# A change to a kernel

A Trainium2 kernel in Tile. Each change is traced through the code before it is run; then its result is given, and at the end why.

## The inputs

From the reference program:

~~~python
D_MODEL = 1024
BATCH = 1
SEQ = 128
DEPTH = 1
DEC_BATCH = 1
DEC_SEQ = 1024
PAST_LEN = 128
GRID_W = 64
HEAD_DIM = 64
N_HEADS = 4
ATTN_W = N_HEADS * 2 * HEAD_DIM
LRU_W = D_MODEL // 4
LRU_BLOCKS = 4
LRU_BW = LRU_W // LRU_BLOCKS
CONV_W = 4
FOURIER_W = D_MODEL // 4
FOURIER_GROUPS = 4
FOURIER_GW = FOURIER_W // FOURIER_GROUPS
MIX_W = ATTN_W + LRU_W + FOURIER_W
IN_W = 3 * ATTN_W + 2 * LRU_W + FOURIER_W
FFN_HIDDEN = -(-8 * D_MODEL // (3 * 256)) * 256
ROPE_BASE = 10000.0
RG_C = 8.0
Q_BLOCK = 128
EPS = 1e-6
kernel_name = "hybrid_diff_lru_fourier_prefix_dit_step"
_drawn_inputs = setup_inputs
def setup_inputs(seed: int = 0) -> dict:
    key = jax.random.key(seed)
    ks = jax.random.split(key, 26)
    f32 = jnp.float32
    D = D_MODEL
    def nrm(k, shape, s=1.0):
        return jax.random.normal(k, shape, f32) * s
    a_c = jax.random.uniform(ks[23], (DEPTH, 2, LRU_W), f32, minval=0.9, maxval=0.999)
    s = a_c ** (1.0 / RG_C)
    lru_lambda = jnp.log(s) - jnp.log1p(-s)
    return {
        'x_prompt': nrm(ks[0], (BATCH, SEQ, D)),
        'x_sample': nrm(ks[1], (DEC_BATCH, DEC_SEQ, D)),
        'cache_k': nrm(ks[2], (DEC_BATCH, DEPTH, PAST_LEN, N_HEADS, 2, HEAD_DIM)),
        'cache_v': nrm(ks[3], (DEC_BATCH, DEPTH, PAST_LEN, N_HEADS, 2 * HEAD_DIM)),
        'state_lru': nrm(ks[4], (DEC_BATCH, DEPTH, 2, LRU_W), 0.5),
        'c': nrm(ks[5], (DEC_BATCH, D)),
        'c_ctx': nrm(ks[6], (D,)),
        'w_mod': nrm(ks[7], (DEPTH, D, 6 * D), 0.5 * D ** -0.5),
        'b_mod': nrm(ks[8], (DEPTH, 6 * D), 0.01),
        'g_pre_mix': 1.0 + nrm(ks[9], (DEPTH, D), 0.05),
        'g_post_mix': 1.0 + nrm(ks[10], (DEPTH, D), 0.05),
        'g_pre_ffn': 1.0 + nrm(ks[11], (DEPTH, D), 0.05),
        'g_post_ffn': 1.0 + nrm(ks[12], (DEPTH, D), 0.05),
        'w_in': nrm(ks[13], (DEPTH, D, IN_W), D ** -0.5),
        'w_out': nrm(ks[14], (DEPTH, MIX_W, D), MIX_W ** -0.5),
        'w_lambda': nrm(ks[15], (DEPTH, 4, HEAD_DIM), 0.1),
        'g_subln': 1.0 + nrm(ks[16], (DEPTH, 2 * HEAD_DIM), 0.05),
        'conv_w': nrm(ks[17], (DEPTH, CONV_W, LRU_W), CONV_W ** -0.5),
        'conv_b': nrm(ks[18], (DEPTH, LRU_W), 0.01),
        'lru_wa': nrm(ks[19], (DEPTH, 2, LRU_BLOCKS, LRU_BW, LRU_BW), LRU_BW ** -0.5),
        'lru_ba': nrm(ks[20], (DEPTH, 2, LRU_W), 0.01),
        'lru_wx': nrm(ks[21], (DEPTH, 2, LRU_BLOCKS, LRU_BW, LRU_BW), LRU_BW ** -0.5),
        'lru_bx': nrm(ks[22], (DEPTH, 2, LRU_W), 0.01),
        'lru_lambda': lru_lambda,
        'w_gate_up': nrm(ks[24], (DEPTH, D, 2 * FFN_HIDDEN), D ** -0.5),
        'w_down': nrm(ks[25], (DEPTH, FFN_HIDDEN, D), FFN_HIDDEN ** -0.5),
    }
def setup_inputs(seed=0):
    import zlib
    import numpy as np
    out = dict(_drawn_inputs(seed))
    spreads = {}
    factors = {'cache_k': 6.989,
     'cache_v': 5.817,
     'state_lru': 4.466,
     'g_post_mix': 3.618,
     'g_pre_ffn': 2.936,
     'g_post_ffn': 4.088,
     'w_lambda': 2.893,
     'g_subln': 6.435,
     'lru_ba': 46.308,
     'lru_bx': 8.0}
    for name, (base, spread) in spreads.items():
        noise = np.random.default_rng([zlib.crc32(name.encode()), seed]).standard_normal(out[name].shape)
        drawn = base * np.exp(spread * noise) if base else spread * noise
        out[name] = __import__('jax').numpy.asarray(drawn.astype(out[name].dtype))
    for name, factor in factors.items():
        out[name] = (out[name] * factor).astype(out[name].dtype)
    return out
~~~

## The kernel

This version passes the check below. Parts that the changes do not touch are left out, as marked.

~~~python
import math
from collections import deque
import numpy as np
import concourse.bass as bass
import concourse.tile as tile
from concourse import mybir
F32 = mybir.dt.float32
F32R = mybir.dt.float32r
AF = mybir.ActivationFunctionType
OP = mybir.AluOpType
AX = mybir.AxisListType
PSUM = bass.MemoryType.PSUM
P = 128
D = 1024
NL = 1024
NP = 128
T = NL + NP
NT = T // P
KT = D // P
CW = 384
NCH = T // CW
HID = 2816
NJ = HID // P
# ... lines 24 to 30 left out
UNITS = [("xf", 0, 0), ("xf", 1, 0), ("k", 0, 0), ("k", 0, 1), ("k", 1, 0), ("k", 1, 1),
         ("q", 0, 0), ("q", 0, 1), ("xr", 0, 0), ("gr", 0, 0), ("xr", 1, 0), ("gr", 1, 0),
         ("q", 1, 0), ("q", 1, 1)]
_BASE = {"xr": 1536, "gr": 1792, "xf": 2048}
# ... lines 35 to 43 left out
def _tables():
# ... lines 45 to 49 left out
    t["dft_l"] = cs.reshape(2, 4, P, 512).transpose(2, 0, 1, 3)
# ... lines 51 to 53 left out
    for b in range(2):
        s = slice(b * 64, b * 64 + 64)
# ... lines 56 to 68 left out
    ang = (rc[:, None, :] * inv[None, :, None]).astype(f32).reshape(32, NL)
# ... lines 70 to 73 left out
def _layout(inp):
    a = {k: np.asarray(v) for k, v in inp.items()}
    o = {}
    o["x"] = np.concatenate([a["x_sample"][0], a["x_prompt"][0]], 0)
    r = np.arange(P)
    cols = []
    for kind, u, p in UNITS:
        if kind in _BASE:
            cols.append(_BASE[kind] + u * P + r)
        else:
            cols.append((512 if kind == "k" else 0) + (4 * u + r // 32) * 64
                        + ((r % 32) // 16) * 32 + p * 16 + r % 16)
    w = a["w_in"][0]
    wu = w[:, np.concatenate(cols)].reshape(KT, P, 14, P).transpose(2, 1, 0, 3)
# ... lines 88 to 95 stand in the diff
    o["w_mod1"] = wm[:, 2048:]
    col = lambda v: v.reshape(-1, P).T
    vec = [col(a["b_mod"][0]), col(a["g_pre_mix"][0]), col(a["g_post_mix"][0]),
           col(a["g_pre_ffn"][0]), col(a["g_post_ffn"][0]), col(a["g_subln"][0]),
           a["conv_w"][0].reshape(4, 2, P).transpose(2, 1, 0).reshape(P, 8),
           col(a["conv_b"][0]), col(a["lru_ba"][0]), col(a["lru_bx"][0]),
           col(a["lru_lambda"][0]), col(a["state_lru"][0, 0]),
           np.stack([a["c"][0].reshape(KT, P), a["c_ctx"].reshape(KT, P)], 2)
           .transpose(1, 0, 2).reshape(P, 16)]
    o["vec"] = np.concatenate(vec, 1)
    bd = np.zeros((P, 2, 2, 2, P), np.float32)
    for gi, n in enumerate(("lru_wa", "lru_wx")):
        for u in range(2):
            for b in range(2):
                s = slice(b * 64, b * 64 + 64)
                bd[s, :, gi, u, s] = a[n][0, :, 2 * u + b].transpose(1, 0, 2)
    o["lru_w"] = bd
    ck = a["cache_k"][0, 0].reshape(P, 8, 2, 2, 16).transpose(3, 2, 4, 1, 0).reshape(64, 8, P)
    o["cache_kt"] = np.concatenate([ck, ck], 0)
    o["cache_v"] = a["cache_v"][0, 0].reshape(P, 512)
    o["w_lambda"] = a["w_lambda"][0].reshape(1, 256)
# ... lines 117 to 119 left out
_OUTS = {"y": (T, D), "new_k": (P, 512), "new_v": (P, 512), "new_h": (2, 256)}
def _body(tc, nc, A):
    PE, ACT, DVE, POOL, SP = nc.tensor, nc.scalar, nc.vector, nc.gpsimd, nc.sync
    def pool(name, bufs=1, side="left", space=None, **kw):
        if space is not None:
            kw["space"] = space
        return tc.alloc_tile_pool(name=name, bufs=bufs, side=side, **kw)
# ... lines 127 to 129 left out
    def copy(eng, out, in_):
        if eng is ACT:
            ACT.activation(out, in_, AF.Copy)
        else:
            eng.tensor_copy(out, in_)
    def lo(out, x, hi, eng=DVE):
        eng.tensor_tensor(out, x, hi.bitcast(F32), op=OP.subtract)
    def rstd(out, ssq, n, eps_ap=None):
        POOL.tensor_scalar(out, ssq, 1.0 / n, EPS if eps_ap is None else eps_ap,
                           op0=OP.mult, op1=OP.add)
        POOL.tensor_tensor(out, out, mhalf[:, :out.shape[1]], op=OP.pow)
    def mm3(out, wh, wl, xh, xl, first, last):
        PE.matmul(out, wh, xl, start=first, stop=False)
        PE.matmul(out, wh, xh, start=False, stop=False)
        PE.matmul(out, wl, xh, start=False, stop=last)
    QH = tc.dram_tile([512, T], F32, name="QH")
    QL = tc.dram_tile([512, T], F32, name="QL")
    KH = tc.dram_tile([512, T], F32, name="KH")
    KL = tc.dram_tile([512, T], F32, name="KL")
    VS = tc.dram_tile([T, 512], F32, name="VS")
# ... lines 150 to 155 stand in the diff
    ident = cp.tile([P, P], F32, name="ident")
    mhalf = cp.tile([P, 16], F32, name="mhalf")
    M = cp.tile([P, 2, 48], F32, name="M")
    S1 = cp.tile([P, 2, KT], F32, name="S1")
    S2 = cp.tile([P, 2, KT], F32, name="S2")
    nlam = cp.tile([P, 1], F32, name="nlam")
    gsub = cp.tile([P, 1], F32, name="gsub")
    cm = cp.tile([P, KT, 32], F32, name="cm")
    V = {k: vec[:, s:e] for k, (s, e) in _V.items()}
    hp = pool("h")
    hh = hp.tile([P, KT, T], F32R, name="hh")
    hl = hp.tile([P, KT, T], F32R, name="hl")
    wp = pool("win")
    st = pool("startup")
    fw = pool("xf", side="right")
    xft = [fw.tile([P, T], F32, name=f"xft{u}") for u in range(2)]
    mm = pool("mm", bufs=2, space=PSUM)
    ax = pool("aux", bufs=1, space=PSUM, side="right")
# ... lines 174 to 176 left out
    def load_x(t):
        n, i = divmod(t, 3)
        if i == 0:
            xch[n] = st.tile([P, 3, D], F32, name=f"x{n}", tag="x", bufs=4)
        xts[t] = xch[n][:, i]
        SP.dma_start(xts[t], A["x"][t * P:(t + 1) * P])
    def load_raw(i):
        raws[i] = wp.tile([P, D], F32, name=f"raw{i}", tag="raw", bufs=2)
        SP.dma_start(raws[i], A["w_in_u"][i])
    def split_w(i):
        w = wp.tile([P, 2, KT, P], F32R, name=f"w{i}", tag="w", bufs=4)
        r = raws.pop(i).rearrange("p (k c) -> p k c", c=P)
        copy(ACT, w[:, 0], r)
        lo(w[:, 1], r, w[:, 0])
        wsl[i] = w
    def mod_mm(bank, w, k):
        n = w.shape[1] // 4
# ... lines 194 to 196 left out
    def mod_rows(bank, pl, name, w):
        rows = pl.tile([P, 512], F32, name=f"rows{name}", tag="rows", bufs=1)
        copy(DVE, rows[:, :w], bank[:, :w])
        return rows
    def mod_cols(rows, name, c0, w, tag):
# ... lines 202 to 206 left out
        cs = slice(c0 // P, c0 // P + 4 * nb)
        bm = V["b_mod"][:, cs].rearrange("p (j b) -> p j b", b=nb)
        for r in range(2):
            DVE.tensor_tensor(M[:, r, cs].rearrange("p (j b) -> p j b", b=nb),
                              bv[:, :, :, r], bm, op=OP.add)
    LD, LM = 3, 1
    SP.dma_start(vec, A["vec"])
    SP.dma_start(ident, A["ident"])
    POOL.memset(mhalf, -0.5)
    POOL.memset(cm, 0.0)
    ACT.activation(cm[:, :, 0:2], V["cond"].rearrange("p (k r) -> p k r", r=2), AF.Silu)
    wm = {}
    def load_wm0(s):
        for q in range(4):
            t = wm[s, q] = st.tile([P, 2, 2, 256], F32, name=f"wm{s}{q}", tag="wm", bufs=6)
            SP.dma_start(t.rearrange("p k g c -> p (k g c)"),
                         A["w_mod0"][s, :, D * q:D * (q + 1)])
# ... lines 224 to 232 left out
    ssx = st.tile([P, NT], F32, name="ssx")
    rsx = st.tile([P, NT], F32, name="rsx")
    junk = hh[:, KT - 1, 0:D]
    def norm_x(t):
        c = slice(t, t + 1)
        ACT.activation(junk, xts[t], AF.Square, accum_out=ssx[:, c])
        rstd(rsx[:, c], ssx[:, c], D)
        DVE.tensor_scalar(xts[t], xts[t], rsx[:, c], None, op0=OP.mult)
    def turn_x(n, k0, k1, eng):
# ... lines 242 to 246 left out
        if k0 == 0:
            xT[n] = st.tile([P, KT, CW], F32, name=f"xT{n}", tag="x", bufs=4)
        copy(eng, xT[n][:, k0:k1], b[:, :k1 - k0, :CW])
    def modulate(n, k):
        u = st.tile([P, CW], F32, name=f"u{n}_{k}", tag="u", bufs=3)
        c0 = n * CW
        for a, b, r in ([(0, CW, 0)] if n < 2 else [(0, 256, 0), (256, CW, 1)]):
            s, h = S1[:, r, k:k + 1], M[:, r, k:k + 1]
            x = xT[n][:, k, a:b]
            ACT.activation(hh[:, k, c0 + a:c0 + b], x, AF.Identity, scale=s, bias=h)
            DVE.tensor_scalar(u[:, a:b], x, s, h, op0=OP.mult, op1=OP.add)
        lo(hl[:, k, c0:c0 + CW], u, hh[:, k, c0:c0 + CW], POOL if (n + 2 * k) % 6 == 1 else DVE)
    rows0 = {}
    def mod0_mm(s):
        bank = aux(f"mod0{s}", "a")
        for k in range(KT):
            w = wm.pop((s, k // 2)) if k % 2 else wm[s, k // 2]
# ... lines 264 to 268 left out
        copy(DVE, rows0[s], bank[:, :P])
    def mod0_cols(s):
        bt = aux(f"modt0{s}", "b")
        PE.transpose(bt[:, :P], rows0.pop(s), ident)
        ks = slice(2 * s, 2 * s + 2)
        v = lambda x: x.rearrange("p (g k) -> p g k", g=2)[:, :, ks]
        bv = bt[:, :P].rearrange("p (g j q) -> p g j q", g=2, j=2)
        for r in range(2):
            DVE.tensor_tensor(v(M[:, r, 0:16]), bv[:, :, :, r], v(V["b_mod"][:, 0:16]), op=OP.add)
            DVE.scalar_tensor_tensor(S1[:, r, ks], M[:, r, 8 + 2 * s:10 + 2 * s], 1.0,
                                     V["g_pre_mix"][:, ks], op0=OP.add, op1=OP.mult)
# ... lines 280 to 300 left out
    for i, (n, k) in enumerate(steps):
        if i + LD < len(steps):
            modulate(*steps[i + LD])
        for u in range(2):
            mm3(psu[u][:, n, :CW], wsl[u][:, 0, k], wsl[u][:, 1, k],
                hh[:, k, n * CW:(n + 1) * CW], hl[:, k, n * CW:(n + 1) * CW],
# ... lines 307 to 319 left out
    src = A["w_lambda"]
    SP.dma_start(wl.rearrange("p a b -> p (a b)"),
                 bass.AP(tensor=src.tensor, offset=src.offset, ap=[[0, P], [1, 256]]))
    pr = st.tile([P, 2, 64], F32, name="pr")
    for i in range(2):
        DVE.tensor_tensor(pr[:, i], wl[:, 2 * i], wl[:, 2 * i + 1], op=OP.mult)
    dt = st.tile([P, 2], F32, name="dt")
    DVE.tensor_reduce(dt, pr, axis=AX.X, op=OP.add)
    ACT.activation(dt, dt, AF.Exp)
    DVE.tensor_tensor(nlam, dt[:, 1:2], dt[:, 0:1], op=OP.subtract)
    DVE.tensor_scalar(nlam, nlam, LI, None, op0=OP.subtract)
    DVE.tensor_scalar(gsub, V["g_subln"], 1.0 - LI, None, op0=OP.mult)
    def mod_gen(mb):
        w = {}
        def load(i):
            s, k = divmod(i, KT)
            w[i] = mb.tile([P, D], F32, name=f"wmb{i}", tag="wmb", bufs=3)
            SP.dma_start(w[i], A["w_mod1"][k * P:(k + 1) * P, s * D:(s + 1) * D])
        for i in range(2):
            load(i)
        for _ in range(4):
            yield
        for s in range(4):
            bank = aux(f"modb{s}", "b")
            for k in range(KT):
# ... lines 345 to 347 left out
                mod_mm(bank, w.pop(i), k)
# ... lines 349 to 351 left out
            mod_cols(rows, f"b{s}", 2048 + s * D, 256, "b")
            yield
        for r in range(2):
            DVE.scalar_tensor_tensor(S2[:, r], M[:, r, 32:40], 1.0, V["g_pre_ffn"],
                                     op0=OP.add, op1=OP.mult)
        DVE.tensor_scalar(S2, S2, math.sqrt(D), None, op0=OP.mult)
        gt = mb.tile([P, 2, 2, KT], F32, name="gt")
        for g, (kk, n) in enumerate(((16, "g_post_mix"), (40, "g_post_ffn"))):
# ... lines 360 to 370 left out
    def store_mix(stage, k, src, parts=3):
# ... lines 372 to 397 left out
        for _ in range(5):
# ... lines 399 to 460 left out
    def lru_consts(f):
# ... lines 462 to 464 left out
        tmp = f.tile([P, 4], F32, name="sptmp")
        ACT.activation(tmp, V["lam"], AF.Exp, scale=-1.0)
        ACT.activation(tmp, tmp, AF.Ln, bias=1.0)
# ... lines 468 to 473 left out
        while not all(n in lru for n in names):
            yield 0.3
    def lru_gates(f, lw):
        for u in range(2):
# ... lines 478 to 492 left out
            for d in range(2):
# ... lines 494 to 498 left out
                for gi, (dst, bn) in enumerate(((i_, "bx"), (r, "ba"))):
                    for n in range(3):
# ... lines 501 to 503 left out
                        ACT.activation(dst[:, n * LCH:(n + 1) * LCH], b[:, :LCH], AF.Sigmoid,
                                       bias=V[bn][:, cc])
# ... lines 506 to 591 left out
    class Queue:
        def __init__(self, wait):
            self.wait, self.ready, self.items = wait, 0.0, deque()
        def step(self):
            while self.items:
                try:
                    return next(self.items[0]) or self.wait
# ... lines 599 to 615 left out
        while any(q.items for q in ql):
            tick(1.0)
    P_ = {}
    def evac(i, ps):
        kind, u, p = UNITS[i]
        src = ps[:, :, :CW]
# ... lines 622 to 676 left out
            r = wp.tile([P, 4, 256], F32, name=f"vr{half}{q}", tag="raw", bufs=2)
# ... lines 678 to 682 left out
    for i in range(2, NU):
        ps = mm.tile([P, 3, 512], F32, name=f"pu{i}", tag="mm")
# ... lines 685 to 700 left out
        v = kv.tile([P, 10, P], F32, name=f"av{h}", tag="av", bufs=2)
        hs = slice(h * P, (h + 1) * P)
        for half, src in ((0, KH), (1, KL)):
# ... lines 704 to 714 left out
    def load_q(h, c):
        q = kv.tile([P, 2, 2, CW], F32R, name=f"qs{h}{c}", tag="qs", bufs=2)
        hs = slice(h * P, (h + 1) * P)
        for half, (s0, s1) in ((0, (QH, QL)), (1, (QL, QH))):
            ps_ = slice(64 * half, 64 * half + 64)
            for st_, src in ((0, s0), (1, s1)):
                s = src[hs].rearrange("(m d) t -> d m t", m=2)
                rdma(SP, q[ps_, st_], s[:, :, c * CW:(c + 1) * CW])
        qsl[h, c] = q
    ckh = {}
    def cache_hi(h):
        ckh[h] = kv.tile([P, 2, P], F32R, name=f"ckh{h}", tag="ckh", bufs=1)
        copy(ACT, ckh[h], heads[h][2])
    def cache_lo(h):
        ks, v, ck = heads[h]
        copy(DVE, ks[0:64, :, NL:NL + P], ckh[h][0:64].bitcast(F32))
        lo(ks[64:128, :, NL:NL + P], ck[64:128], ckh[h][64:128])
    mm.release()
    vp = pool("vps", bufs=6, space=PSUM, reuse_waits="tile")
    load_v(1)
    def v_tile(half, t, b):
        cs = slice(256 * half, 256 * half + 256)
        ts_ = slice(t * P, (t + 1) * P)
        b = b[:, :256]
        for k in range(KT):
            mm3(b, hh[:, k, ts_], hl[:, k, ts_], vw[half][0][:, k], vw[half][1][:, k],
                k == 0, k == KT - 1)
            yield k
        if half:
            vs = vst[:, t % 8]
        else:
            vs = (kq["nk"][:, 256 * (t % 2):256 * (t % 2) + 256] if t % 4 > 1 else
                  wp.tile([P, D], F32, name=f"vs{t}", tag="raw", bufs=2)[:, :256])
        copy(ACT, vs, b)
        SP.dma_start(VS[ts_, cs], vs)
        if t == NT - 1:
            SP.dma_start(A["new_v"][:, cs], vs)
    for t in range(NT):
# ... lines 753 to 757 left out
    P_["lru"].release()
    P_["res"].release()
    P_["kq"].release()
    vp.release()
    kv = pool("kv", side="right", reuse_waits="tile")
    aw = pool("aw", side="right")
    sc = pool("sc", bufs=2, space=PSUM, reuse_waits="tile")
    vst = wp.tile([P, 8, 256], F32, name="vst", tag="w", bufs=4)
    def v_second():
        for t in range(NT):
            yield from v_tile(1, t, aux(f"v1{t}", "ab"[t % 2]))
    vgen = v_second()
    def v_steps(n):
        for _ in range(n):
            next(vgen, None)
    def load_wo(k):
        wor[k] = al.tile([P, D], F32, name=f"wor{k}", tag="wor", bufs=2)
        SP.dma_start(wor[k], A["w_out"][k * P:(k + 1) * P])
    def split_wo(k, n):
        c = slice(512 * n, 512 * n + 512)
        copy(ACT, woh[:, k, c], wor[k][:, c])
    def split_wo_lo(k, n):
        c = slice(512 * n, 512 * n + 512)
        lo(wol[:, k, c], wor[k][:, c], woh[:, k, c])
    LEAD, VS1, VS2, VS3, V1, V2 = 3, 3, 2, 3, 8, 44
    units = [(h, t) for h in range(NH) for t in range(NT)]
    N = len(units)
    U = {}
    def scores(n, m, part=(0, 3)):
        h, t = units[n]
        ks = heads[h][0]
        c, i = divmod(t, 3)
        q = qsl[h, c]
        lat = t < 8
        w, nb, k0 = (CW, 3, 0) if lat else (P, 1, NL + P)
# ... lines 793 to 804 left out
        DVE.tensor_reduce(nm, s, axis=AX.XY, op=OP.max, negate=True)
        U[n]["s", m] = (s, nm, nb * w)
    def expo(n, m):
# ... lines 808 to 810 left out
        ACT.activation(p[:, :w].rearrange("p (n c) -> p n c", n=s.shape[1]), s, AF.Exp,
                       bias=nm, accum_out=ss)
        U[n]["p", m] = (p, ss)
    def coef(n):
# ... lines 815 to 817 left out
        DVE.scalar_tensor_tensor(c, c, nlam, d["p", 0][1], op0=OP.mult, op1=OP.mult)
        d["c"] = c
    def weights(n, eng):
# ... lines 821 to 824 left out
        if eng is DVE:
            DVE.scalar_tensor_tensor(w[:, :nk], p1, d["c"], p0, op0=OP.mult, op1=OP.add)
        else:
            POOL.tensor_scalar(w[:, :nk], p1, d["c"], 1.0, op0=OP.mult, op1=OP.mult)
            POOL.tensor_tensor(w[:, :nk], w[:, :nk], p0, op=OP.add)
        d["w"] = w
    def tgroup(n, g, eng, extra=None):
# ... lines 832 to 837 left out
        if extra is not None:
            PE.transpose(b[:, CW:], U[extra]["on"], ident)
        th = aw.tile([P, CW], F32, name=f"th{n}{g}", tag="wth", bufs=6)
        copy(eng, th[:, :kn * P], b[:, :kn * P])
# ... lines 842 to 854 left out
    def ocopy(n):
        o = aw.tile([P, P], F32, name=f"ob{n}", tag="ob", bufs=3)
        copy(ACT, o, U[n]["o"])
        U[n]["o"] = o
    def osquare(n):
        d = U[n]
        o = d["o"]
        jk = aw.tile([P, P], F32, name=f"jk{n}", tag="jk", bufs=1)
        so = aw.tile([P, 1], F32, name=f"so{n}", tag="so", bufs=4)
        ACT.activation(jk, o, AF.Square, accum_out=so)
        d["so"] = so
    def oscale1(n):
# ... lines 867 to 869 left out
        POOL.tensor_scalar(e0, s0, EPS, s0, op0=OP.mult, op1=OP.mult)
        rstd(d["so"], d["so"], P, e0)
    def oscale2(n):
        d = U[n]
        on = aw.tile([P, P], F32, name=f"on{n}", tag="on", bufs=3)
        DVE.tensor_scalar(on, d["o"], d["so"], None, op0=OP.mult)
        d["on"] = on
    stg = {}
    def finish_hi(n, ps):
        h, t = units[n]
        c, i = divmod(t, 3)
        if i == 0:
            stg[h, c] = (al.tile([P, CW], F32R, name=f"mxh{n}", tag="mxh", bufs=2),
                         al.tile([P, CW], F32R, name=f"mxl{n}", tag="mxl", bufs=2))
        s = slice(i * P, (i + 1) * P)
        ACT.activation(stg[h, c][0][:, s], ps, AF.Copy, scale=gsub)
    def finish_lo(n, ps):
        h, t = units[n]
        c, i = divmod(t, 3)
        mh, ml = stg[h, c]
        s = slice(i * P, (i + 1) * P)
        DVE.scalar_tensor_tensor(ml[:, s], ps, gsub, mh[:, s].bitcast(F32),
                                 op0=OP.mult, op1=OP.subtract)
        if i == 2:
            for dst, t_ in ((MH, mh), (ML, ml)):
                rdma(SP, dst[h * P:(h + 1) * P, c * CW:(c + 1) * CW], t_)
        del U[n]
    mt, xt = {}, {}
    def load_mix(t, ks=((0, KT),)):
        if t not in mt:
            mt[t] = [mx.tile([P, KT, P], F32R, name=f"mt{n}{t}", tag=f"mt{n}", bufs=2)
                     for n in "hl"]
        for k0, k1 in ks:
            for dst, src in zip(mt[t], (MH, ML)):
                rdma(SP, dst[:, k0:k1], src[k0 * P:k1 * P, t * P:(t + 1) * P]
                     .rearrange("(k p) t -> p k t", p=P))
    def load_x1in(t):
        xt[t] = mx.tile([P, D], F32, name=f"x1{t}", tag="x1", bufs=2)
        SP.dma_start(xt[t], A["x"][t * P:(t + 1) * P])
    KORD = [4, 5, 6, 7, 0, 1, 2, 3]
    def grow(dst, gi, r):
        s = GR[gi, 8 * r:8 * r + 8, :]
        SP.dma_start(dst, bass.AP(tensor=s.tensor, offset=s.offset, ap=[[0, P], [1, D]]))
    def oproj_mm(t, o):
        a, b = mt.pop(t)
        for n in range(2):
            c = slice(512 * n, 512 * n + 512)
            for ki, k in enumerate(KORD):
# ... lines 918 to 945 stand in the diff
    def op_gen():
        for t in range(NT):
            if t == 0:
                load_mix(1)
                load_x1in(1)
            opsum[t] = [op[t % 2].tile([P, 512], F32, name=f"op{t}{n}", tag=f"op{n}")
                        for n in range(2)]
            for ki, _ in enumerate(oproj_mm(t, opsum[t])):
                yield t, ki
    opg = op_gen()
    def has(n):
        return 0 <= n < N
# ... lines 958 to 966 left out
    for n in range(N + 7):
        a, t_, v, c = n, n - 3, n - 4, n - 6
        if n == LEAD:
            v_steps(NT * KT + 1)
            wp.release()
            hp.release()
            ax.release()
            wo = pool("wo")
            woh = wo.tile([P, KT, D], F32R, name="woh")
            wol = wo.tile([P, KT, D], F32R, name="wol")
            mx = pool("mx")
            al = pool("al")
            tp = pool("tp", bufs=1, space=PSUM, side="right")
            G1 = mx.tile([P, D], F32, name="G1")
            ovec = mx.tile([P, NT, 4], F32, name="ovec")
            grow(G1, 0, 0)
        if n == N - 2:
            load_mix(0, ((4, KT), (0, 3)))
        if n == N:
            load_mix(0, ((3, 4),))
            load_x1in(0)
            sc.release()
            dn = pool("dnps", bufs=2, space=PSUM)
            op = [pool(f"op{i}", space=PSUM) for i in range(2)]
# ... lines 991 to 1013 left out
        if N < n < N + 7:
            next(opg)
# ... lines 1016 to 1021 left out
        if has(n - 1):
            coef(n - 1)
            if not on_dve:
                weights(n - 1, POOL)
# ... lines 1026 to 1033 left out
        elif has(c) and not has(t_):
            bt = tp.tile([P, 512], F32, name=f"tl{n}", tag="tp")
            PE.transpose(bt[:, CW:], U[c]["on"], ident)
        if has(c):
            finish_hi(c, bt[:, CW:])
# ... lines 1039 to 1042 left out
        if N < n < N + 7:
            next(opg)
        if has(a):
            expo(a, 1)
        if has(c):
            finish_lo(c, bt[:, CW:])
        if has(v - 1):
            oscale2(v - 1)
        if has(n - 1) and on_dve:
            weights(n - 1, DVE)
        if 4 <= n < 28 and n % 3 != 2:
            split_wo((n - 4) // 3, 0 if n % 3 == 1 else 1)
        if 5 <= n < 29 and n % 3 != 0:
            split_wo_lo((n - 5) // 3, 0 if n % 3 == 2 else 1)
        if has(a) and units[a][1] == 6 and units[a][0] + 1 < NH:
            cache_hi(units[a][0] + 1)
        if has(a) and units[a][1] == 7 and units[a][0] + 1 < NH:
            cache_lo(units[a][0] + 1)
    tp.release()
# ... lines 1062 to 1241 stand in the diff
    fv = fin.tile([P, NT, 2], F32, name="fv")
    xr = {}
# ... lines 1244 to 1250 stand in the diff
        for n in range(2):
            DVE.scalar_tensor_tensor(x[:, n], fg.pop((t, n)), fv[:, t, 0:1], x[:, n],
                                     op0=OP.mult, op1=OP.add)
            if t == NT - 1:
# ... lines 1255 to 1280 stand in the diff
    import concourse.bacc as _bacc
    from concourse.bass_utils import run_bass_kernel_spmd as _run
    arrays = _layout(inputs)
    nc = _bacc.Bacc("TRN2", target_bir_lowering=False, num_devices=1)
    A = {}
    for n, a in arrays.items():
        A[n] = nc.dram_tensor("in_" + n, a.shape, mybir.dt.from_np(a.dtype), kind="ExternalInput").ap()
    for n, s in _OUTS.items():
        A[n] = nc.dram_tensor("out_" + n, s, F32, kind="ExternalOutput").ap()
    with tile.TileContext(nc) as tc:
        with tc.manual_schedule():
            _body(tc, nc, A)
    r = _run(nc, [{"in_" + n: a for n, a in arrays.items()}], core_ids=[0]).results[0]
    y = r["out_y"]
    return (y[NL:].reshape(1, NP, D), y[:NL].reshape(1, NL, D),
            r["out_new_k"].reshape(1, 1, NP, NH, 2, 64), r["out_new_v"].reshape(1, 1, NP, NH, 128),
            r["out_new_h"].reshape(1, 1, 2, 256))
~~~

## The check

Each version is built for the chip and then run in the instruction-level simulator with its race detector on. The run must end, and the outputs must be finite and agree with the reference within bounds. A version can fail by a data race, a semaphore race, a deadlock, NaN or inf, wrong values, a read of memory that it has not written, or a refusal by the build. The simulator fills memory that was never written with NaN and refuses most reads of bytes that still belong to an earlier tile. Tile gives a tile its slot at its first write; tiles of one tag take their slots in the order in which the code first writes them, while other ready work may be reordered; a deadlock over slots is found when the kernel is built.

## Change 1, to the kernel above

~~~diff
--- before.py
+++ after.py
@@ -88,8 +88,9 @@
     o["w_in_u"] = wu.reshape(14, P, D)
     o["w_in_v"] = w[:, 1024:1536].reshape(KT, P, 2, 256).transpose(2, 1, 0, 3).reshape(2, P, 2 * D)
     g = a["w_gate_up"][0].reshape(KT, P, 2, NJ, P).transpose(3, 2, 1, 0, 4)
-    o["w_gu"] = g.reshape(2 * NJ, P, D)
-    o["w_down"] = a["w_down"][0]
+    o["w_gu"] = g.reshape(NJ, 2, P, D).transpose(0, 2, 1, 3).reshape(NJ, P, 2 * D)
+    o["w_down"] = (a["w_down"][0].reshape(NJ // 2, 2, P, 2, 512).transpose(0, 3, 2, 1, 4)
+                   .reshape(NJ, P, D))
     o["w_out"] = a["w_out"][0]
     wm = a["w_mod"][0]
     o["w_mod0"] = wm[:, :2048].reshape(KT, P, 2, 4, 256).transpose(3, 1, 0, 2, 4).reshape(4, P, 4 * D)
@@ -150,6 +151,8 @@
     MH = tc.dram_tile([D, T], F32, name="MH")
     ML = tc.dram_tile([D, T], F32, name="ML")
     X1 = tc.dram_tile([T, D], F32, name="X1")
+    FS = tc.dram_tile([5, P, D], F32, name="FS")
+    H2B = tc.dram_tile([4, P, D], F32, name="H2B")
     GR = tc.dram_tile([2, 16, P], F32, name="GR")
     cp = pool("const")
     vec = cp.tile([P, NV], F32, name="vec")
@@ -918,28 +921,30 @@
                 mm3(o[n], a[:, k], b[:, k], woh[:, k, c], wol[:, k, c], ki == 0, ki == KT - 1)
                 if ki % 2:
                     yield
-    HA, HB, H0 = 5, 6, 2
     def rstd2(v):
         POOL.tensor_scalar(v[:, 0:1], v[:, 0:1], v[:, 1:2], D * EPS, op0=OP.add, op1=OP.add)
         POOL.tensor_tensor(v[:, 0:1], v[:, 0:1], mhalf[:, 0:1], op=OP.pow)
     otm = {}
     def oproj_sq(t, n):
         if n == 0:
-            otm[t] = mx.tile([P, 2, 512], F32, name=f"tm{t}", tag="tm", bufs=2)
+            otm[t] = mo.tile([P, 2, 512], F32, name=f"tm{t}", tag="tm", bufs=2)
         ACT.activation(otm[t][:, n], opsum[t][n], AF.Square, accum_out=ovec[:, t, n:n + 1])
-    def oproj_post(t):
+    def oproj_post1(t):
         o, tm, v = opsum.pop(t), otm[t], ovec[:, t]
         x = xt[t].rearrange("p (n c) -> p n c", c=512)
         rstd2(v)
-        if t == 8:
-            grow(G1, 0, 1)
         for n in range(2):
             DVE.scalar_tensor_tensor(tm[:, n], o[n], v[:, 0:1], G1[:, 512 * n:512 * n + 512],
                                      op0=OP.mult, op1=OP.mult)
             DVE.tensor_tensor(x[:, n], x[:, n], tm[:, n], op=OP.add)
             ACT.activation(tm[:, n], x[:, n], AF.Square, accum_out=v[:, 2 + n:3 + n])
-        SP.dma_start(X1[t * P:(t + 1) * P], xt[t])
+        if t == 7:
+            grow(G1, 0, 1)
+        (SP if t < NT - 1 else ACT).dma_start(X1[t * P:(t + 1) * P], xt[t])
         rstd2(v[:, 2:4])
+    def oproj_post2(t):
+        tm, v = otm[t], ovec[:, t]
+        x = xt[t].rearrange("p (n c) -> p n c", c=512)
         for n in range(2):
             DVE.tensor_scalar(tm[:, n], x[:, n], v[:, 2:3], None, op0=OP.mult)
     opsum = {}
@@ -1062,180 +1067,336 @@
     al.release()
     aw.release()
     kv.release()
+    PD = ()
+    PT, NS0, NS, HK, HK0, KO2, HQ, MD = (5, 4), 4, 9, (7, 7), (2, 3), 5, 1, 2
     ring = pool("ring", side="right")
-    h2 = pool("h2", side="right")
-    gh = h2.tile([P, KT, T], F32R, name="gh")
-    gl = h2.tile([P, KT, T], F32R, name="gl")
-    slots = [ring.tile([P, 2, KT, P], F32R, name=f"gu{i}") for i in range(2)]
-    graw = {}
-    def load_gu(i):
-        graw[i] = ring.tile([P, D], F32, name=f"gr{i}", tag="gr", bufs=2)
-        SP.dma_start(graw[i], A["w_gu"][i])
-    def split_gu(i):
-        w = slots[i % 2]
-        r = graw.pop(i).rearrange("p (k c) -> p k c", c=P)
-        copy(ACT, w[:, 0], r)
-        lo(w[:, 1], r, w[:, 0])
-    def h2_half(t, q):
-        r = 0 if t < 8 else 1
+    raw = [ring.tile([P, 2, D], F32, name="raw_gu0")]
+    t2, t3 = [ring.tile([P, 512], F32, name=n) for n in ("t2", "t3")]
+    slots = [ring.tile([P, 2, 512], F32R, name=f"gu{i}") for i in range(NS0)]
+    avp = pool("av", side="right", reuse_waits="tile")
+    AV = [[avp.tile([P, 7, 4, 64 * PT[0]], F32R, name=f"av0{h}") for h in range(2)]]
+    mo = pool("mo", side="right")
+    def load_gu(g):
+        SP.dma_start(raw[g % 2].rearrange("p a c -> p (a c)"), A["w_gu"][g % NJ])
+    PRODS = (0, 3, 1, 4, 6, 2, 5)
+    def weight_sums(g):
+        r = raw[g % 2]
+        POOL.tensor_tensor(t3, r[:, 1, 512:], r[:, 1, :512], op=OP.subtract)
+        POOL.tensor_tensor(t2, t3, r[:, 0, :512], op=OP.add)
+        POOL.tensor_tensor(r[:, 1, :512], r[:, 1, :512], r[:, 0, :512], op=OP.subtract)
+    def prep(q):
+        g, p = divmod(q, 7)
+        if g >= 2 * NJ:
+            return
+        r = raw[g % 2]
+        if q == 0:
+            weight_sums(0)
+        b11, b21, b12, b22 = r[:, 0, :512], r[:, 0, 512:], r[:, 1, :512], r[:, 1, 512:]
+        src = (b11, t2, b21, t3, b12, b21, b22)[p]
+        w = slots[q % NS]
+        copy(ACT, w[:, 0], src)
+        lo(w[:, 1], src, w[:, 0])
+        if p == 2:
+            POOL.tensor_tensor(b21, b21, t2, op=OP.subtract)
+        elif p == 5 and g + 1 < 2 * NJ:
+            weight_sums(g + 1)
+        elif p == 6 and g + 2 < 2 * NJ:
+            load_gu(g + 2)
+    def token_split(dst, u, i, vs, src):
+        c = slice(64 * i, 64 * i + 64)
+        copy(ACT, dst[0][:, vs, :, c], src)
+        lo(dst[1][:, vs, :, c], src, dst[0][:, vs, :, c])
+    def token_operands1(dst, u, i):
+        token_split(dst, u, i, slice(0, 2), u[:, 0:4:2])
+        token_split(dst, u, i, slice(2, 3), u[:, 3:4])
+        a11, a21, a12, a22 = [u[:, j] for j in range(4)]
+        POOL.tensor_tensor(a22, a21, a22, op=OP.add)
+        POOL.tensor_tensor(a21, a11, a21, op=OP.subtract)
+        POOL.tensor_tensor(a11, a22, a11, op=OP.subtract)
+        POOL.tensor_tensor(a12, a12, a11, op=OP.subtract)
+    def token_operands2(dst, u, i):
+        token_split(dst, u, i, slice(3, 7), u)
+    hu, hb = {}, {}
+    def h2_turn(t, q):
         tm = otm[t].rearrange("p n c -> p (n c)")
-        b = dn.tile([P, 512], F32, name=f"ot{t}{q}", tag="dn")
-        u = mx.tile([P, 4, P], F32, name=f"ou{t}{q}", tag="ou", bufs=1)
+        hb[t, q] = b = dn.tile([P, 512], F32, name=f"ot{t}{q}", tag="dn")
         for i in range(4):
             k = 4 * q + i
             PE.transpose(b[:, i * P:(i + 1) * P], tm[:, k * P:(k + 1) * P], ident)
+    def h2_mod(t, q):
+        r = 0 if t < 8 else 1
+        if q == 0:
+            hu[t] = mo.tile([P, 4, 4, 64], F32, name=f"ou{t}", tag="ou", bufs=1)
+        u, b = hu[t], hb.pop((t, q))
         for i in range(4):
             k = 4 * q + i
-            DVE.tensor_scalar(u[:, i], b[:, i * P:(i + 1) * P], S2[:, r, k:k + 1],
-                              M[:, r, 24 + k:25 + k], op0=OP.mult, op1=OP.add)
-        s = (slice(None), slice(4 * q, 4 * q + 4), slice(t * P, (t + 1) * P))
-        copy(ACT, gh[s], u)
-        lo(gl[s], u, gh[s])
-    H2 = {(2, H0): (0, 0), (2, H0 + 1): (0, 1)}
-    for t in range(2, NT):
-        H2[t, HA + (t == 2)] = (t - 1, 0)
-        H2[t, HB + (t == 2)] = (t - 1, 1)
+            o, x = u[:, 2 * q:2 * q + 2, i], b[:, i * P:(i + 1) * P].rearrange("p (h c) -> p h c", h=2)
+            if t == 8 or q == HQ:
+                ACT.activation(o, x, AF.Identity, scale=S2[:, r, k:k + 1],
+                               bias=M[:, r, 24 + k:25 + k])
+            else:
+                DVE.tensor_scalar(o, x, S2[:, r, k:k + 1], M[:, r, 24 + k:25 + k],
+                                  op0=OP.mult, op1=OP.add)
+    def h2_store(t):
+        SP.dma_start(H2B[t - PT[0]], hu[t].rearrange("p a k c -> p (a k c)"))
     load_mix(2)
     oproj_sq(0, 0)
     oproj_sq(0, 1)
-    oproj_post(0)
+    oproj_post1(0)
+    oproj_post2(0)
     load_x1in(2)
     oproj_sq(1, 0)
     for t, ki in opg:
         if ki == 6 and t + 2 < NT:
             load_mix(t + 2)
-        if (t, ki) in H2:
-            h2_half(*H2[t, ki])
         if t > 1 and ki == 3:
             oproj_sq(t, 0)
+            if t - 2 < PT[0] and t > 2:
+                token_operands2(AV[0], hu[t - 2], t - 2)
+        if t == 2 and ki in HK0:
+            h2_turn(0, HK0.index(ki))
+            if ki == HK0[1]:
+                h2_mod(0, 0)
+                h2_mod(0, 1)
+                token_operands1(AV[0], hu[0], 0)
+        if (t, ki) == (2, KO2):
+            token_operands2(AV[0], hu[0], 0)
+        for q in range(2):
+            if t > 1 and ki == HK[q]:
+                h2_turn(t - 1, q)
         if ki == 7:
             oproj_sq(t, 1)
-            oproj_post(t)
+            oproj_post1(t)
+            if t > 1:
+                h2_mod(t - 1, 0)
+                h2_mod(t - 1, 1)
+                if PT[0] <= t - 1 < 7:
+                    h2_store(t - 1)
+            oproj_post2(t)
+            if 1 < t <= PT[0]:
+                token_operands1(AV[0], hu[t - 1], t - 1)
             if t + 2 < NT:
                 load_x1in(t + 2)
         if t == 6 and ki == 0:
             load_gu(0)
-            load_gu(1)
-        if t == 7 and ki == 4:
-            split_gu(0)
-        if t == 8 and ki == 4:
-            split_gu(1)
-    def gu_mm(ps, i, k, n):
-        w = slots[i % 2]
-        c = slice(n * CW, (n + 1) * CW)
-        mm3(ps[:, n, :CW], w[:, 0, k], w[:, 1, k], gh[:, k, c], gl[:, k, c],
-            k == 0, k == KT - 1)
-    def gu_chunk(ps, i, n, hooks={}):
-        for k in range(KT):
-            gu_mm(ps, i, k, n)
-            if k in hooks:
-                hooks[k]()
+        if t >= 7 and ki in (2, 4) and 2 * (t - 7) + (ki == 4) < NS0:
+            prep(2 * (t - 7) + (ki == 4))
     op[1].release()
-    ga = pool("ga", bufs=1, space=PSUM, side="right", reuse_waits="tile")
-    ps0 = ga.tile([P, 3, 512], F32, name="g0", tag="ga")
-    gu_chunk(ps0, 0, 0)
-    gu_chunk(ps0, 0, 1, {7: lambda: h2_half(8, 0)})
-    op[0].release()
-    gb = pool("gb", bufs=1, space=PSUM)
-    ps1 = gb.tile([P, 3, 512], F32, name="g1", tag="gb")
-    gu_chunk(ps1, 1, 0, {1: lambda: h2_half(8, 1)})
-    gu_chunk(ps0, 0, 2)
-    load_gu(2)
-    load_gu(3)
-    gu_chunk(ps1, 1, 1, {1: lambda: split_gu(2)})
-    gu_chunk(ps1, 1, 2)
+    ga = pool("ga", space=PSUM, side="right", reuse_waits="tile")
     mx.release()
     wo.release()
-    fp = pool("ffn")
-    acc = fp.tile([P, NT, D], F32, name="acc")
-    dslot = [fp.tile([P, 2, D], F32R, name=f"dw{i}") for i in range(2)]
-    draw, hid, sil = {}, {}, {}
-    def load_d(j):
-        draw[j] = fp.tile([P, D], F32, name=f"dr{j}", tag="dr", bufs=2)
-        SP.dma_start(draw[j], A["w_down"][j * P:(j + 1) * P])
-    dw = {}
-    def split_d(j, w):
-        w = dw[j] = w.rearrange("p h (k c) -> p h k c", k=KT) if len(w.shape) == 3 else w
-        w = dw[j] = w.rearrange("p h k c -> p h (k c)")
-        r = draw.pop(j)
-        copy(ACT, w[:, 0], r)
-        lo(w[:, 1], r, w[:, 0])
-    def gu_unit(i, between=None):
-        if i < 2:
-            ps = (ps0, ps1)[i]
+    fp = pool("ffn", reuse_waits="tile")
+    slots += [fp.tile([P, 2, 512], F32R, name=f"gu{i}") for i in range(NS0, NS)]
+    raw.append(fp.tile([P, 2, D], F32, name="raw_gu1"))
+    load_gu(1)
+    h2_store(7)
+    draw, dwt, hid, acc, units_q = {}, {}, {}, {}, deque()
+    LEADQ = 6
+    def product(q):
+        g, p = divmod(q, 7)
+        a, w = PRODS[p], slots[q % NS]
+        ah, al_ = AV[g // NJ]
+        n = 64 * PT[g // NJ]
+        i = q % 6
+        b = (ga if i < 4 else gb).tile([P, 512], F32, name=f"g{q}", tag=f"g{i}")[:, :n]
+        for k in range(4):
+            c = slice(k * P, (k + 1) * P)
+            mm3(b, w[:, 0, c], w[:, 1, c], ah[:, a, k, :n], al_[:, a, k, :n], k == 0, k == 3)
+        return b
+    TMP, late = {}, []
+    def after(q, b):
+        g, p = divmod(q, 7)
+        n = 64 * PT[g // NJ]
+        def tmp(tag, new=False):
+            if new:
+                TMP[tag] = fp.tile([P, 64 * PT[0]], F32, name=f"{tag}{g}", tag=tag, bufs=1)
+            return flat(TMP[tag][:, :n])
+        def add(out, x):
+            DVE.tensor_tensor(out, flat(b), x, op=OP.add)
+        flat = lambda x: x.rearrange("p (t c) -> p t c", c=64)
+        half = lambda h: TMP["h"][:, :2 * n].rearrange("p (t h c) -> p t h c", h=2, c=64)[:, :, h]
+        if p == 0:
+            copy(ACT, tmp("s1", True), flat(b))
+        elif p == 1:
+            add(tmp("u2", True), tmp("s1"))
+        elif p == 2:
+            TMP["h"] = fp.tile([P, P * PT[0]], F32, name=f"hf{g}", tag="hf", bufs=1)
+            add(half(0), tmp("s1"))
+            ACT.activation(half(0), half(0), AF.Silu)
+        elif p == 3:
+            add(tmp("u3", True), tmp("u2"))
+        elif p == 4:
+            add(half(1), tmp("u3"))
+            add(tmp("u2"), tmp("u2"))
+        elif p == 5:
+            add(tmp("u3"), tmp("u3"))
+            ACT.activation(tmp("u3"), tmp("u3"), AF.Silu)
+            (POOL if g % NJ >= MD else DVE).tensor_tensor(half(1), half(1), tmp("u3"), op=OP.mult)
         else:
-            ps = (ga, gb)[i % 2].tile([P, 3, 512], F32, name=f"g{i}", tag=("ga", "gb")[i % 2])
-            for k in range(KT):
-                for n in range(3):
-                    gu_mm(ps, i, k, n)
-                if k == 1 and i + 1 < 2 * NJ:
-                    split_gu(i + 1)
-                if k == 3 and 1 < i < 2 * NJ - 2:
-                    load_gu(i + 2)
-        j, up = divmod(i, 2)
-        src = ps[:, :, :CW]
-        if not up:
-            s = fp.tile([P, 3, CW], F32, name=f"sil{j}", tag="sil", bufs=1)
-            ACT.activation(s, src, AF.Silu)
-            sil[j] = s
+            add(tmp("u2"), tmp("u2"))
+            DVE.tensor_tensor(half(0), half(0), tmp("u2"), op=OP.mult)
+            h = TMP["h"][:, :2 * n]
+            hid[g] = fp.tile([P, 2, P * PT[0]], F32R, name=f"hd{g}", tag="hd", bufs=4)
+            copy(ACT, hid[g][:, 0, :2 * n], h)
+            late.append(lambda: lo(hid[g][:, 1, :2 * n], h, hid[g][:, 0, :2 * n]))
+    def load_d(i):
+        if i < 2 * NJ:
+            draw[i] = fp.tile([P, 2, 512], F32, name=f"dr{i}", tag="dr", bufs=2)
+            SP.dma_start(draw[i].rearrange("p a c -> p (a c)"), A["w_down"][i % NJ])
+    def split_d(i, w=None):
+        if i >= 2 * NJ:
+            return
+        if w is None:
+            w = fp.tile([P, 2, 2, 512], F32R, name=f"dw{i}", tag="dw", bufs=3)
+            w = [w[:, :, a] for a in range(2)]
+        r = draw.pop(i)
+        for a in range(2):
+            copy(ACT, w[a][:, 0], r[:, a])
+            lo(w[a][:, 1], r[:, a], w[a][:, 0], POOL if i in PD else DVE)
+        dwt[i] = w
+        if i + 2 == NJ:
+            stage[0] = fp.tile([P, 4, 4, 64], F32, name="ub0", tag="dr", bufs=2)
+            load_stage(0)
         else:
-            s = sil.pop(j)
-            DVE.tensor_tensor(s, src, s, op=OP.mult)
-            a = fp.tile([P, T], F32R, name=f"hh{j}", tag="hdh", bufs=4)
-            b = fp.tile([P, T], F32R, name=f"hl{j}", tag="hdl", bufs=4)
-            sf = s.rearrange("p n c -> p (n c)")
-            if between is not None:
-                between()
-            copy(ACT, a, sf)
-            hid[j] = (a, b)
-            return lambda: lo(b, sf, a)
-    def down(js, first=False, later=None, post=None):
-        def mms(b, t, n, js_):
-            ts_, c = slice(t * P, (t + 1) * P), slice(512 * n, 512 * n + 512)
-            for j in js_:
-                a, l = hid[j]
-                w = dw[j]
-                mm3(b, a[:, ts_], l[:, ts_], w[:, 0, c], w[:, 1, c], j == js[0], j == js[-1])
-        for t in range(NT):
-            bs = [dn.tile([P, 512], F32, name=f"d{js[0]}_{t}{n}", tag="dn") for n in range(2)]
-            if t == 0 and len(js) > 2:
-                mms(bs[0], t, 0, js[:-1])
-                mms(bs[1], t, 1, js[:-1])
+            load_d(i + 2)
+    def down_mms(b, ip, js, t, n):
+        ts_ = slice(t * P, (t + 1) * P)
+        for j in js:
+            h = hid[NJ * ip + j]
+            w = dwt[NJ * ip + j // 2 * 2 + n][j % 2]
+            mm3(b, h[:, 0, ts_], h[:, 1, ts_], w[:, 0], w[:, 1], j == js[0], j == js[-1])
+    def down(ip, js, t, n, post=None):
+        b = dn.tile([P, 512], F32, name=f"d{ip}{js[0]}_{t}{n}", tag="dn")
+        down_mms(b, ip, js, t, n)
+        if js[0] == 0:
+            if n == 0:
+                acc[ip, t] = ac.tile([P, D], F32, name=f"acc{ip}{t}", tag=f"acc{t}", bufs=1)
+        o = acc[ip, t][:, 512 * n:512 * n + 512]
+        if js[0] == 0:
+            copy(ACT, o, b)
+        else:
+            DVE.tensor_tensor(o, b, o, op=OP.add)
+        if post is not None:
+            post(t, n)
+        elif ip == 0 and js[-1] == NJ - 1:
+            SP.dma_start(FS[t][:, 512 * n:512 * n + 512], o)
+    stage = {}
+    def load_stage(t):
+        SP.dma_start(stage[t].rearrange("p a k c -> p (a k c)"), H2B[t])
+    def start_pass_b():
+        nonlocal avp
+        avp.release()
+        avp = pool("avb", side="right", reuse_waits="tile")
+        AV.append([avp.tile([P, 7, 4, 64 * PT[1]], F32R, name=f"av1{h}") for h in range(2)])
+        G2 = avp.tile([P, D], F32, name="G2")
+        jk = avp.tile([P, 512], F32, name="fj")
+        fv = avp.tile([P, PT[0], 2], F32, name="fv")
+        stage[1] = G2.rearrange("p (a k c) -> p a k c", a=4, c=64)
+        for t in (2, 3):
+            stage[t] = avp.tile([P, 4, 4, 64], F32, name=f"ub{t}", tag="xr", bufs=2)
+        for t in range(1, 4):
+            load_stage(t)
+        for t in range(PT[1]):
+            token_operands1(AV[1], stage[t], t)
+            yield
+        yield
+        yield
+        for t in range(PT[1]):
+            token_operands2(AV[1], stage[t], t)
+            if t == 0:
+                load_d(NJ)
+            yield
+        yield True
+        grow(G2, 1, 0)
+        while units_q and units_q[0][1] == 0:
+            yield
+        for t in range(PT[0]):
+            a, x = [avp.tile([P, D], F32, name=f"{n}{t}", tag="xr", bufs=2) for n in ("fa", "xr")]
+            SP.dma_start(a, FS[t])
+            SP.dma_start(x, X1[t * P:(t + 1) * P])
+            for _ in range(4):
+                yield
+            for n in range(2):
+                ACT.activation(jk, a[:, 512 * n:512 * n + 512], AF.Square,
+                               accum_out=fv[:, t, n:n + 1])
+                POOL.tensor_tensor(a[:, 512 * n:512 * n + 512], a[:, 512 * n:512 * n + 512],
+                                   G2[:, 512 * n:512 * n + 512], op=OP.mult)
+                yield
+                yield
+            rstd2(fv[:, t])
+            yield
             for n in range(2):
                 c = slice(512 * n, 512 * n + 512)
-                mms(bs[n], t, n, js[-1:] if t == 0 and len(js) > 2 else js)
-                if first:
-                    copy(ACT, acc[:, t, c], bs[n])
-                else:
-                    DVE.tensor_tensor(acc[:, t, c], bs[n], acc[:, t, c], op=OP.add)
-                if post is not None:
-                    post(t, n)
-            if t == 1 and later is not None:
-                later()
+                DVE.scalar_tensor_tensor(x[:, c], a[:, c], fv[:, t, 0:1], x[:, c],
+                                         op0=OP.mult, op1=OP.add)
+                yield
+            SP.dma_start(A["y"][t * P:(t + 1) * P], x)
+            yield
     load_d(0)
     load_d(1)
-    NPAIR = NJ // 2
-    for pr in range(NPAIR):
-        last = pr == NPAIR - 1
-        gu_unit(4 * pr)
-        later = gu_unit(4 * pr + 1)
-        if pr and not last:
-            down((2 * pr - 2, 2 * pr - 1), pr == 1, later)
-        else:
-            later()
-        if pr:
-            load_d(2 * pr)
-            load_d(2 * pr + 1)
-        gu_unit(4 * pr + 2)
-        split_d(2 * pr, (slots if last else dslot)[0])
-        if last:
-            gu_unit(4 * pr + 3, lambda: split_d(2 * pr + 1, slots[1]))()
-        else:
-            later = gu_unit(4 * pr + 3)
-            split_d(2 * pr + 1, dslot[1])
-            later()
-    h2.release()
-    fin = pool("fin", side="right")
+    nprep, H8, QD, QD0 = NS0, 4, 3, 5
+    extra = None
+    HOLD, KEEP = 10, 8
+    for g in range(2 * NJ):
+        ip, j = divmod(g, NJ)
+        nt = PT[ip]
+        if j % 2 == 0:
+            credit = 0.01
+        for p in range(7):
+            q = 7 * g + p
+            while nprep <= q + LEADQ:
+                prep(nprep)
+                nprep += 1
+            if q == 4:
+                op[0].release()
+                gb = pool("gb", space=PSUM, reuse_waits="tile")
+            b = product(q)
+            if q in (H8, H8 + 1):
+                h2_turn(8, q - H8)
+                h2_mod(8, q - H8)
+            if q == H8 + 1:
+                h2_store(8)
+                mo.release()
+                ac = pool("acc")
+            after(q, b)
+            if late and p == 0:
+                late.pop()()
+            if j % 2 and p in (2, 5) and (ip, j, p) != (0, NJ - 1, 5):
+                split_d(NJ * ip + j - 1 + (p == 5))
+            credit += 2 * nt / 14
+            if extra is not None:
+                if next(extra, 1):
+                    extra = None
+            if units_q and units_q[0][1] < ip and units_q[0][0] <= q:
+                down(*units_q.popleft()[1:])
+            while (units_q and units_q[0][1] == ip and credit >= 1 and units_q[0][0] <= q
+                   and (ip or j < NJ - 2 or len(units_q) > HOLD)):
+                down(*units_q.popleft()[1:])
+                credit -= 1
+        if j % 2 and j < NJ - 1:
+            for n in range(2):
+                for t in range(nt):
+                    units_q.append((q + (QD0 if j == 1 else QD), ip, (j - 1, j), t, n))
+        if j == NJ - 1 and ip == 0:
+            for n in range(2):
+                for t in range(nt):
+                    units_q.append((q + (QD0 if j == 1 else QD), ip, (j - 1, j), t, n))
+            extra = start_pass_b()
+            step = 0
+            while len(units_q) > KEEP or not step:
+                down(*units_q.popleft()[1:])
+                step += 1
+                if step == 2:
+                    late.pop()()
+                if step >= 2 and extra:
+                    if next(extra):
+                        ready = True
+                if step == 9:
+                    split_d(NJ - 1)
+            for i, u in enumerate(units_q):
+                units_q[i] = (q + 2 * i + 1,) + u[1:]
+    avp.release()
+    fin = pool("fin", side="right", reuse_waits="tile")
     G2 = [fin.tile([P, D], F32, name=f"G2{r}") for r in range(2)]
     for r in range(2):
         grow(G2[r], 1, r)
@@ -1244,7 +1405,7 @@
     def load_x1(t):
         xr[t] = fin.tile([P, D], F32, name=f"xr{t}", tag="xr", bufs=4)
         SP.dma_start(xr[t], X1[t * P:(t + 1) * P])
-    for t in range(4):
+    for t in range(PT[0], NT):
         load_x1(t)
     def out_tile(t):
         x = xr[t].rearrange("p (n c) -> p n c", c=512)
@@ -1255,26 +1416,31 @@
                 SP.dma_start(A["y"][t * P:(t + 1) * P, 512 * n:512 * n + 512], x[:, n])
         if t < NT - 1:
             SP.dma_start(A["y"][t * P:(t + 1) * P], xr[t])
-        if t + 4 < NT:
-            load_x1(t + 4)
     fg = {}
     def post(t, n):
-        c = slice(512 * n, 512 * n + 512)
+        o = acc[1, t][:, 512 * n:512 * n + 512]
+        t += PT[0]
         jk = fin.tile([P, 512], F32, name=f"fj{t}{n}", tag="fj", bufs=1)
-        ACT.activation(jk, acc[:, t, c], AF.Square, accum_out=fv[:, t, n:n + 1])
+        ACT.activation(jk, o, AF.Square, accum_out=fv[:, t, n:n + 1])
         g = fg[t, n] = fin.tile([P, 512], F32, name=f"fg{t}{n}", tag="fg", bufs=4)
-        DVE.tensor_tensor(g, acc[:, t, c], G2[0 if t < 8 else 1][:, c], op=OP.mult)
+        DVE.tensor_tensor(g, o, G2[0 if t < 8 else 1][:, 512 * n:512 * n + 512], op=OP.mult)
         if n:
             rstd2(fv[:, t])
-        elif t:
+        elif t > PT[0]:
             out_tile(t - 1)
-    down((NJ - 4, NJ - 3, NJ - 2, NJ - 1), post=post)
+    late.pop()()
+    while units_q:
+        down(*units_q.popleft()[1:])
+    for t in range(PT[1]):
+        for n in range(2):
+            down(1, (NJ - 2, NJ - 1), t, n, post)
     out_tile(NT - 1)
     fin.release()
     ring.release()
     gb.release()
     dn.release()
     ga.release()
+    ac.release()
     fp.release()
     cp.release()
 def kernel(**inputs):
~~~

### Trace

Step 1. The hunks in order.
- `_layout`: new row orders for `w_gu` (NJ rows of P × 2D) and `w_down` (NJ rows of P × D).
- DRAM: `FS` [5,P,D] and `H2B` [4,P,D].
- `oproj_*`: `otm` moves to pool `mo`; the post is cut in two; the `G1` reload moves to t = 7; the last X1 store is issued from ACT.
- FFN: pools `ring`, `avp`, `mo`, `fp`, `ac`, `ga` (tags g0–g3), `gb` (g4, g5); seven products per hidden tile; two token passes of 5 and 4 tiles; a queue of down units; generator `start_pass_b`.
- Tail: `fin` serves tiles 5–8 only.

Step 2. Layouts. `w_gu` row j is [p, gate/up, k·128+c], so `b11` is gate with k<4, `b21` gate with k≥4, and `b12`, `b22` the same for up. `w_down` becomes (pair, n, p, a, 512), row 2·pair+n. The reader `dwt[NJ * ip + j // 2 * 2 + n][j % 2]` picks that row and half. They match.

Step 3. Is the seven-product algebra right?
- Tokens: `u[:, 2q+h]` holds k-half q, token half h, so u0..u3 = A11, A21, A12, A22. `token_operands1` stores A11, A12, A22, then forms S1=A21+A22, S3=A11−A21, S2=S1−A11, S4=A12−S2. `token_operands2` puts S2, S3, S4, S1 at 3..6.
- Weights: t3=B22−B12, t2=t3+B11, b12:=B12−B11; after p=2, b21:=B21−t2.
- With `PRODS = (0, 3, 1, 4, 6, 2, 5)`: A11·B11, S2·t2, A12·B21, S3·t3, S1·(B12−B11), A22·(B21−t2), S4·B22.
- `after`: half 0 = P0+P2 = C11. u3 = P0+P1+P3; half 1 = u3+P4 = C22. u3+P5 = C21, since P5 carries the minus sign. u2 = P0+P1+P4, and +P6 gives C12.

Gate C11 meets up C12, and gate C21 meets up C22. The values are right.

Step 4. Scratch order in `prep`. t2 is last read at p=2 and t3 at p=3; `weight_sums(g + 1)` overwrites them at p=5. `load_gu(g + 2)` comes at p=6, after b22 is split. Early prep q=0..3 needs only raw[0], loaded at t=6. raw[1] is loaded before prep 5. With lead 6 and nine slots, slot (q+6)%9 was last used by product q−3.

Step 5. `opg` trips. Twelve `next` calls leave t=1, ki=4. At t=2, ki=3, `oproj_sq(2, 0)` wants a third `tm` tile with bufs=2 while otm[0] still awaits `h2_turn(0, 1)`, written just below. A cycle? ACT waits for those PE transposes. They read otm[0], finished by `oproj_post2(0)`, and write the second `dn` slot; the first was written at ki=2. Nothing there needs the waiting ACT instruction, so PE advances and frees the slot.

Tile 1: turn and mod at t=2, ki=7, `token_operands2` at t=3, ki=3; `ou` is free by then. Tile 4 closes at t=6, ki=3. Stores: tiles 5 and 6 in the loop, 7 after it, 8 at q=5. All of AV[0] and H2B gets written.

Step 6. PSUM banks. During q=0..3: dn 2, op[0] 2, ga 4, eight in all. At q=4 `op[0].release()` precedes gb with two tags. No matmul output exceeds 512 columns (320, 256, 512).

Step 7. SBUF bytes, pass B.
- cp: vec 512, ident 512, mhalf 64, M 384, S1 and S2 128, nlam and gsub 64, cm 1024 = 2688.
- ring: 8192+4096+16384 = 28672.
- fp: slots 20480, raw 8192, s1/u2/u3 3840, hf 2560, hd 20480, dr 8192, dw 24576 = 88320.
- ac: 20480.
- avb: 57344+4096+2048+64+8192 = 71744.

The sum is 211904, against about 208 KiB (about 212,800): about 900 bytes left. Pass A after `mo` leaves: 211840. The opg loop: 2688+65536+28832+28672+71680+12288 = 209696. Each fits the figure of about 208 KiB in the Trainium skill's SBUF page; cp tiles in left-out lines could eat the margin.

Step 8. Does `yield True` fall where it does no harm? In the main loop `if next(extra, 1): extra = None` would drop the generator and lose tiles 0–4. In pass A each pair adds 10 units and 14·10/14+0.01 = 10.01 credit, so all 10 go before the next ten arrive (first pair: ready at 13+5=18, done by 27). In j=20, 21 nothing is popped, since `len(units_q) > HOLD` is 10>10. The queue then holds 20. The step loop pops 12, with `next` at steps 2..12: eleven calls. Yields: four operands1, two bare, four operands2, then True as the eleventh. True is taken inside the step loop, exactly.

Step 9. Slots at the pass change. split_d(20) gives `ub0` the slot of dr20. Step 8 does `load_d(NJ)` after tile 0's operands2, the last reader of ub0. Step 9 splits dr21, then loads dr23. dw21 needs a slot: dw18 finished at step 5. The eight leftovers run at q=154..168; split 23 at q=166 takes dw20's slot, whose last unit ran at 158. hd24 at q=174 follows hd20's last use at 168. The lo half of hid[21] runs at step 2, before its first unit at step 11.

Step 10. FS and output. FS is stored by the last units, q≤168. The generator leaves its `while ... units_q[0][1] == 0` at q=169, so FS loads follow the stores in the code; Tile tracks both accesses. It needs 60 yields and has 139 products. acc[1,t] reuses tag acc{t} after those stores. G2 aliases stage[1], but `grow(G2, 1, 0)` follows operands2. Tiles 5–8 use four `xr` slots and `post` shifts t by 5 after reading acc[1, t]. Every y row is written once.

Step 11. Operand rules. POOL touches only SBUF tiles (raw, t2, u, half, u3, a among them); the Trainium skill's PSUM page bars it from PSUM. DVE adds take one PSUM input each. Names bound late (`gb`, `ac`, `stage`) are set before their first call, and `nonlocal avp` is legal.

Step 12. No fault stands. The riskiest new access is the FS reload in `start_pass_b`, which depends on the generator surviving; the count of eleven `next` calls closes it. What remains is the margin of about 900 bytes and the builder's treatment of the `tm` order in step 5. The forecast is a pass.

Verdict before the run: it passes the check (chance of passing: 82 in 100).

### Result

The version passed the check.

## Why change 1 passed

A near version read memory that it had not written, or went out of bounds:

~~~text
RuntimeError: Attempt to read data for sbuf tensor hd43_14333 (id: 1339) accessed memory that's potentially conflicting with
  - hd39_13689 (line 1238, 
~~~

From that version to this one:

~~~diff
--- before.py
+++ after.py
@@ -1068,5 +1068,6 @@
     aw.release()
     kv.release()
-    PT, NS0, NS, HK, HK0, KO2, HQ = (5, 4), 4, 9, (7, 7), (2, 3), 5, 1
+    PD = ()
+    PT, NS0, NS, HK, HK0, KO2, HQ, MD = (5, 4), 4, 9, (7, 7), (2, 3), 5, 1, 2
     ring = pool("ring", side="right")
     raw = [ring.tile([P, 2, D], F32, name="raw_gu0")]
@@ -1191,5 +1192,5 @@
     h2_store(7)
     draw, dwt, hid, acc, units_q = {}, {}, {}, {}, deque()
-    LEADQ = 7
+    LEADQ = 6
     def product(q):
         g, p = divmod(q, 7)
@@ -1231,5 +1232,5 @@
             add(tmp("u3"), tmp("u3"))
             ACT.activation(tmp("u3"), tmp("u3"), AF.Silu)
-            POOL.tensor_tensor(half(1), half(1), tmp("u3"), op=OP.mult)
+            (POOL if g % NJ >= MD else DVE).tensor_tensor(half(1), half(1), tmp("u3"), op=OP.mult)
         else:
             add(tmp("u2"), tmp("u2"))
@@ -1252,5 +1253,5 @@
         for a in range(2):
             copy(ACT, w[a][:, 0], r[:, a])
-            lo(w[a][:, 1], r[:, a], w[a][:, 0], POOL if i % NJ < 2 else DVE)
+            lo(w[a][:, 1], r[:, a], w[a][:, 0], POOL if i in PD else DVE)
         dwt[i] = w
         if i + 2 == NJ:
@@ -1334,7 +1335,7 @@
     load_d(0)
     load_d(1)
-    nprep, H8 = NS0, 4
+    nprep, H8, QD, QD0 = NS0, 4, 3, 5
     extra = None
-    HOLD, KEEP = 10, 6
+    HOLD, KEEP = 10, 8
     for g in range(2 * NJ):
         ip, j = divmod(g, NJ)
@@ -1376,9 +1377,9 @@
             for n in range(2):
                 for t in range(nt):
-                    units_q.append((q + 3, ip, (j - 1, j), t, n))
+                    units_q.append((q + (QD0 if j == 1 else QD), ip, (j - 1, j), t, n))
         if j == NJ - 1 and ip == 0:
             for n in range(2):
                 for t in range(nt):
-                    units_q.append((q + 3, ip, (j - 1, j), t, n))
+                    units_q.append((q + (QD0 if j == 1 else QD), ip, (j - 1, j), t, n))
             extra = start_pass_b()
             step = 0
@@ -1428,4 +1429,5 @@
         elif t > PT[0]:
             out_tile(t - 1)
+    late.pop()()
     while units_q:
         down(*units_q.popleft()[1:])
~~~

The place where it breaks most easily is the low half of each hidden tile. `after` writes only `hid[g][:, 0, ...]` at p=6; the low half is deferred by `late.append(lambda: lo(hid[g][:, 1, :2 * n], ...))`. `if late and p == 0: late.pop()()` runs it at the start of the next hidden tile, and `if step == 2:` runs it for g=21.

After g=43 no p=0 follows, so only the new `late.pop()()` before the final `while units_q:` can write that half. The reader is `down(1, (NJ - 2, NJ - 1), t, n, post)`, whose matmuls take `h[:, 1, ts_]` of `hid[43]`.

The near version lacks that line. With `bufs=4`, hd43 takes the slot of hd39 (43−4), and its message names a read of `hd43_14333` conflicting with `hd39_13689`. That fits exactly: half 1 still held hd39's bytes. The message does not print the index read; half 1 is the only part that `down` reads and that was left unwritten. The other differing lines alter lead, engine choice and delays, and drop no write of hd43.

The deciding rule, that a tile's bytes are written before they are read, is enforced by the check and shown by the message; who writes them is read from the code.

On a chip. No chip run of this version is shown, and a pass in the simulator leaves that open.

The trace in hindsight. The forecast was right, but no step closed the deciding risk. Step 9 followed the deferred low half only for `hid[21]` ("runs at step 2, before its first unit at step 11"); the same question for hid[43], closed by the tail's `late.pop()()`, was never asked. Step 12 named the FS reload as riskiest instead.

Recounted: 12 pops give eleven `next` calls; 60 yields against 139 products; the pass B total of 211904 leaves about 900 bytes.

The result settles for the builder the space doubt of step 7 and the `tm` order of step 5. Step 5's twelve `next` calls and step 7's `cp` list rest partly on left-out lines.

To carry over. When a change defers a tile's second write to the next loop trip, as `late` does here, check that something after the last trip runs the final deferred write before its reader.
